# A change to a kernel

A Trainium2 kernel in Tile. Each change is traced through the code before it is run; then its result is given, and at the end why.

## The inputs

From the reference program:

~~~python
D_MODEL = 1024
BATCH = 1
SEQ = 1024
DEPTH = 1
CHUNK = 64
Q_BLOCK = 128
NORM_EPS = 1e-6
MLA_HEADS = 8
MLA_Q_RANK = 384
MLA_KV_RANK = 256
MLA_NOPE = 64
MLA_ROPE = 32
MLA_QK_DIM = MLA_NOPE + MLA_ROPE
MLA_V = 64
ROPE_THETA = 10000.0
FOX_HEADS = 8
FOX_HEAD_DIM = 64
FOX_WIDTH = FOX_HEADS * FOX_HEAD_DIM
SSM_HEADS = 16
SSM_HEAD_DIM = 64
SSM_INNER = SSM_HEADS * SSM_HEAD_DIM
SSM_GROUPS = 2
SSM_STATE = 128
SSM_CONV = 4
SSM_XBC = SSM_INNER + 2 * SSM_GROUPS * SSM_STATE
D_FF = 2816
FFN_CONV = 3
N_BRANCH = 3
MLA_OUT = MLA_HEADS * MLA_V
MLA_IN = MLA_Q_RANK + MLA_KV_RANK + MLA_ROPE
FOX_IN = 3 * FOX_WIDTH + FOX_HEADS
SSM_IN = SSM_INNER + SSM_XBC + SSM_HEADS
GATE_IN = N_BRANCH * D_MODEL
D_IN = MLA_IN + FOX_IN + SSM_IN + GATE_IN
kernel_name = "hybrid_mla_fox_ssd_gated_block"
~~~

The reference program's inputs, by name, type and shape:

~~~text
x: float32 [1, 1024, 1024]
positions: int32 [1, 1024]
norm_mix_g: float32 [1, 1024]
w_in: float32 [1, 1024, 7864]
b_gate: float32 [1, 3072]
mla_q_norm_g: float32 [1, 384]
mla_w_uq: float32 [1, 384, 768]
mla_kv_norm_g: float32 [1, 256]
mla_w_ukv: float32 [1, 256, 1024]
mla_q_gain: float32 [1, 96]
mla_k_gain: float32 [1, 96]
fox_q_gain: float32 [1, 64]
fox_k_gain: float32 [1, 64]
fox_b_f: float32 [1, 8]
ssm_conv_w: float32 [1, 4, 1536]
ssm_conv_b: float32 [1, 1536]
ssm_dt_bias: float32 [1, 16]
ssm_A_log: float32 [1, 16]
ssm_D: float32 [1, 16]
ssm_norm_g: float32 [1, 1024]
w_br_mla: float32 [1, 512, 1024]
w_br_fox: float32 [1, 512, 1024]
w_br_ssm: float32 [1, 1024, 1024]
w_out: float32 [1, 1024, 1024]
norm_ffn_g: float32 [1, 1024]
ffn_w_up: float32 [1, 1024, 5632]
ffn_conv_w: float32 [1, 3, 5632]
ffn_conv_b: float32 [1, 5632]
ffn_w_down: float32 [1, 2816, 1024]
~~~

## The kernel

This version passes the check below. Parts that the changes do not touch are left out, as marked.

~~~python
import math
from contextlib import ExitStack
import numpy as np
import concourse.bass as bass
import concourse.tile as tile
from concourse import mybir
from concourse.masks import make_identity
from concourse._compat import with_exitstack
F32 = mybir.dt.float32
F32R = mybir.dt.float32r
BF16 = mybir.dt.bfloat16
I32 = mybir.dt.int32
# ... lines 13 to 17 left out
P = 128
D = 1024
S = 1024
NT = S // P
# ... lines 22 to 29 left out
NFH = NFF // 2
# ... lines 31 to 33 left out
def block_kernel(ctx: ExitStack, tc: tile.TileContext, x, positions, norm_mix_g, w_in, b_gate,
# ... lines 35 to 39 left out
    V, A, G, T, SY = nc.vector, nc.scalar, nc.gpsimd, nc.tensor, nc.sync
    def TP(name, bufs, **kw):
        if kw.get("space") != DRAM:
            kw["reuse_waits"] = "tile"
        return tc.tile_pool(name=name, bufs=bufs, **kw)
# ... lines 45 to 71 left out
    wsum_d = scratch([NFH, P, 4, 512], "wsum_d")
# ... lines 73 to 79 left out
    G.affine_select(out=tri, in_=ones, compare_op=ALU.is_ge, fill=0.0, base=0,
                    pattern=[[1, P]], channel_multiplier=-1)
    strict = const([P, P], F32, "strict")
    G.affine_select(out=strict, in_=ones, compare_op=ALU.is_gt, fill=0.0, base=0,
                    pattern=[[-1, P]], channel_multiplier=1)
    mfox = const([P, P], BF16, "mfox")
    G.memset(mfox, 0.0)
    G.affine_select(out=mfox, in_=mfox, compare_op=ALU.is_ge, fill=NEG, base=0,
                    pattern=[[-1, P]], channel_multiplier=1)
# ... lines 89 to 101 left out
    def uid(s):
        cnt[0] += 1
        return f"{s}_{cnt[0]}"
# ... lines 105 to 127 left out
        for _ in range(3):
# ... lines 129 to 141 left out
        for _ in range(3):
# ... lines 143 to 161 left out
    def norm_root(spool, ss, on_pool=False, fix=lambda i: i):
        v = spool.tile([P, 1], F32, name=uid("nv"), tag="nv")
        fix(V.tensor_scalar(v, ss, 1.0 / D, EPS, op0=ALU.mult, op1=ALU.add))
# ... lines 165 to 193 left out
    pjp = ExitStack()
# ... lines 195 to 199 left out
    def rope_tables(rp):
        def rt():
            return rp.tile([P, NT, 16], F32, name=uid("rt"), tag="rt", bufs=8)
        def rts(a, m, b):
            o = rt()
            G.tensor_scalar(o, a, float(m), float(b), op0=ALU.mult, op1=ALU.add)
# ... lines 206 to 215 left out
        tc.keep_in_program_order(G.tensor_copy(pos_f, pos_i))
# ... lines 217 to 255 left out
        yield
        tc.keep_in_program_order(V.scalar_tensor_tensor(out=ra, in0=rc, scalar=-1.0, in1=rc, op0=ALU.mult, op1=ALU.max))
        tc.keep_in_program_order(A.activation(sin, rc, AF.Sin))
        tc.keep_in_program_order(A.activation(cos, ra, AF.Sin, bias=hpi, scale=-1.0))
    def columns(rp):
# ... lines 261 to 278 left out
        yield
# ... lines 280 to 285 left out
        for dst, srcs in ((pc_f1, (ffn_conv_w[:, 0, :], ffn_conv_w[:, 1, :])),
# ... lines 287 to 290 left out
            yield
# ... lines 292 to 296 left out
    pmla = ExitStack()
    chp = pmla.enter_context(TP("chp", 1, side="right"))
# ... lines 299 to 304 left out
    uqp = pmla.enter_context(TP("uqp", 1, side="right"))
    uqv = mla_w_uq[0].rearrange("(k p) c -> p k c", p=P)
    ukvv = mla_w_ukv[0].rearrange("(k p) c -> p k c", p=P)
    with ExitStack() as p0:
        mp = p0.enter_context(TP("mp0", 2))
        pa = ExitStack()
        ap_ = pa.enter_context(TP("ap", 2, side="right"))
        xts = []
        def load_x(t, fix=lambda i: i):
            xt = ap_.tile([P, D], F32, name=uid("xt"), tag="xt", bufs=3)
# ... lines 315 to 328 left out
        gmix = ap_.tile([P, D], F32, name="gmix", tag="gmix", bufs=1)
        row = ap_.tile([P, D], F32, name=uid("xn"), tag="xn")[0:1, :]
# ... lines 331 to 395 left out
        def compressed(t, p1, p2):
# ... lines 397 to 404 left out
            V.tensor_scalar(v[:, 0:1], ss[:, 0:1], 1.0 / 384, EPS, op0=ALU.mult, op1=ALU.add)
            V.tensor_scalar(v[:, 1:2], ss[:, 1:2], 1.0 / 256, EPS, op0=ALU.mult, op1=ALU.add)
# ... lines 407 to 427 left out
        def wsteps(pcs):
# ... lines 429 to 432 left out
            for hl, src in pcs:
# ... lines 434 to 436 left out
                if len(raws) > 6:
                    yield
                    one()
            while raws:
                yield
# ... lines 442 to 466 left out
        for t in range(NT):
# ... lines 468 to 470 left out
            if t == 1:
                next(tables)
            if t == 5:
                for _ in ustep:
                    pass
                step = wsteps([(parts(uk, k, c, 256), ukvv[:, k, c:c + 256])
                               for c in range(0, 1024, 256) for k in range(2)])
                next(step)
            if t == 6:
                next(tables, None)
                pa.close()
                ukp = pmla.enter_context(TP("ukp", 1, side="right"))
# ... lines 483 to 485 left out
                for _ in step:
                    pass
                vraws = []
                pvr = ExitStack()
                vrp = pvr.enter_context(TP("vrp", 1, side="right"))
# ... lines 491 to 497 left out
            if t >= 2:
                next(cols, None)
# ... lines 500 to 510 left out
            if 1 <= t <= 4:
                next(ustep, None)
                next(ustep, None)
    pw0 = ctx.enter_context(ExitStack())
# ... lines 515 to 520 left out
    pvr.close()
    with ExitStack() as pm:
# ... lines 523 to 528 left out
        def rope(eng, dst, src, c, s):
            a, b = src[:, :, 0:16], src[:, :, 16:32]
            t1, t2, t3, t4 = (mp.tile([P, 8, 16], F32, name=uid("rp"), tag=f"rp{i}", bufs=1) for i in range(4))
# ... lines 532 to 534 left out
            pin(eng.tensor_mul(t4, b, c))
            pin(eng.tensor_sub(dst[:, :, 0:16], t1, t2))
            pin(eng.tensor_add(dst[:, :, 16:32], t3, t4))
# ... lines 538 to 548 left out
        def kv_part(t, qn):
# ... lines 550 to 570 left out
            V.tensor_scalar(vq, ssq, 1.0 / 96, EPS, op0=ALU.mult, op1=ALU.add)
# ... lines 572 to 603 left out
        def pieces(h, l, srcs, shape):
            raws = []
            for i, (hs, ls, src) in enumerate(srcs):
# ... lines 607 to 609 left out
                if i > 0:
                    yield
                    split_here(*raws.pop(0))
            yield
# ... lines 614 to 624 left out
        def values():
            nonlocal step
            i = next(fxv)
            if i == NT:
                for _ in step:
                    pass
                vcols.append(v2)
            fox_values(i)
            next(step, None)
# ... lines 634 to 637 left out
        for t in range(NT):
# ... lines 639 to 647 left out
            next(step, None)
# ... lines 649 to 651 left out
            next(step, None)
# ... lines 653 to 661 left out
        for i in fxv:
            fox_values(i)
            next(step, None)
        for _ in step:
            pass
        units = 0
        def fx_bank():
            return acc("fx", "mv" if units % 3 == 2 else "mm")
# ... lines 670 to 675 left out
        for t in range(6):
# ... lines 677 to 680 left out
            units = t
            fx_head.append(fx_bank())
            fx_part(fx_head[t], t, 0, 4, lambda k: w0[0][:, k, :], lambda k: w0[1][:, k, :])
        units = 0
    pmla.close()
    pfl = ctx.enter_context(ExitStack())
    fpl = pfl.enter_context(TP("fill", 2, side="right"))
    w_first = [w0]
    for j in (2, 3):
        raw = fpl.tile([P, 2, 512], F32, name=uid("raw"), tag="wr")
        SY.dma_start(raw, w_inv[:, 2 * j:2 * j + 2, C_FQ:C_FQ + 512])
        w_first.append([fpl.tile([P, 2, 512], F32R, name=uid(n_), tag=n_) for n_ in ("wh", "wl")])
# ... lines 693 to 698 left out
    pf = ExitStack()
    fp = pf.enter_context(TP("fp", 1, side="right"))
# ... lines 701 to 705 left out
    yv, yn, e, rec, s_, s2, q_, mn = (ft(n) for n in ("yv", "yn", "e", "rec", "s_", "s2", "q_", "mn"))
# ... lines 707 to 711 left out
    V.tensor_mul(s_, e, rec)
    V.tensor_mul(s2, s_, s_)
    V.tensor_scalar_mul(q_, s2, 1.0 / 17)
    for c in (15, 13, 11, 9, 7, 5, 3):
        V.scalar_tensor_tensor(out=q_, in0=q_, scalar=1.0 / c, in1=s2, op0=ALU.add, op1=ALU.mult)
    V.scalar_tensor_tensor(out=q_, in0=q_, scalar=1.0, in1=s_, op0=ALU.add, op1=ALU.mult)
    V.tensor_scalar_max(mn[:, :, 8:24], yv[:, :, 8:24], 0.0)
    V.scalar_tensor_tensor(out=dt, in0=q_[:, :, 8:24], scalar=2.0, in1=mn[:, :, 8:24],
                           op0=ALU.mult, op1=ALU.add)
    lf = ft("lf", (P, NT, 8))
    V.tensor_scalar_min(mn[:, :, 0:8], yv[:, :, 0:8], 0.0)
    V.scalar_tensor_tensor(out=lf, in0=q_[:, :, 0:8], scalar=-2.0, in1=mn[:, :, 0:8],
                           op0=ALU.mult, op1=ALU.add)
    def gate_sums():
# ... lines 726 to 728 left out
        yield
# ... lines 730 to 738 left out
        yield
# ... lines 740 to 766 left out
        yield
# ... lines 768 to 777 left out
        yield
# ... lines 779 to 781 left out
        yield
        pt = tps([P, P])
        T.transpose(pt, cum, ident)
        ct = fp.tile([P, P], F32, name="ct", tag="ct")
        A.activation(ct, pt, AF.Copy)
        SY.dma_start(cum_d, ct)
    down_k, down_stores = iter(range(NFH)), []
# ... lines 789 to 808 stand in the diff
        kp = pin
        b = lambda hl, half, k: f32(hl[half][:, k:k + 2, :])
        stage = lambda: fpl.tile([P, 2, 512], F32, name=uid("Tf"), tag="t4", bufs=4)
        fine = lambda t, k, u: split_here(t[0][:, k:k + 2, :], t[1][:, k:k + 2, :], u)
        us = []
        for k in (0, 2):
            u = stage()
            us.append(u)
            kp(V.tensor_sub(u, b(hnl, 1, k + 4), b(hnl, 1, k)))
# ... lines 818 to 823 stand in the diff
            yield
        for i, k in enumerate((0, 2)):
            u = us[i]
            T4f.append(stage())
            kp(V.tensor_sub(T4f[-1], b(hnh, 0, k + 4), u))
            kp(V.tensor_add(T4f[-1], T4f[-1], b(hnl, 0, k + 4)))
# ... lines 830 to 832 left out
            yield
        for i in range(2):
            split_here(*T4p[i], T4f[i])
            yield
    gates = [(b, j) for b in (1, 0, 2) for j in range(NK)]
    GP = 1
    def gate_cols(b, j):
        return w_inv[:, :, C_G + b * D + j * P:C_G + b * D + j * P + P]
    def pair_gates(n):
        return gates[2 + 2 * (n - 6):4 + 2 * (n - 6)]
    def conv_raws(pool, tag):
        return [pool.tile([P, NK, P], F32, name=uid("wr"), tag=tag, bufs=2) for _ in range(2)]
    def conv_load(n, tiles):
# ... lines 846 to 849 left out
        for t, e in zip(tiles, srcs):
            SY.dma_start(t, e)
        return tiles
# ... lines 853 to 858 left out
    def conv_first():
        r = conv_load(0, conv_raws(fpl, "wr"))
        hl = lambda: [fpl.tile([P, NK, P], F32R, name=uid(n_), tag=n_) for n_ in ("wh", "wl")]
        yield
        S_ = [fpl.tile([P, NK, P], F32, name=uid("S"), tag="t4", bufs=4) for _ in range(2)]
        conv_sums(*r, *S_)
        yield
# ... lines 866 to 872 left out
        yield
# ... lines 874 to 876 left out
        def tile(self, shape, dt, name, tag):
            i = self.tags.setdefault(tag, len(self.tags))
            self.turn[tag] = j = 1 - self.turn.get(tag, 1)
            c0 = 16 * (2 * i + j)
            t = self.flat[:, c0:c0 + 16]
            return t if dt is F32 else t.bitcast(dt)
    with ExitStack() as px:
        xp = px.enter_context(TP("xp", 2))
        xs_ = Columns(small)
        def load_part(w, n, j, c0):
            if n == 0:
                raw = fpl.tile([P, 2, 512], F32, name=uid("raw"), tag="wr")
# ... lines 889 to 894 left out
            elif j < 2:
# ... lines 896 to 898 left out
            else:
                hl = [fpl.tile([P, 2, 512], F32R, name=uid(n_), tag=n_) for n_ in ("wh", "wl")]
# ... lines 901 to 914 left out
        def qk_pair(ps, ss):
            v = xs_.tile([P, 16], F32, name=uid("fv8"), tag="fv8")
            kp = pin
            kp(V.tensor_scalar(v, ss, 1.0 / 64, EPS, op0=ALU.mult, op1=ALU.add))
            r = xs_.tile([P, 16], F32, name=uid("fr8"), tag="fr8")
            rsqrt(xs_, r, v, 16, kp)
            for i, p in enumerate(ps):
# ... lines 922 to 924 left out
                yield qn
        def qk_out(qn, which, t):
# ... lines 927 to 930 left out
            sh = xp.tile([P, 4, P], F32R, name=uid("fsh"), tag="fsh")
            sl = xp.tile([P, 4, P], F32R, name=uid("fsl"), tag="fsl")
            A.activation(sh, pt, AF.Copy, scale=col)
            V.scalar_tensor_tensor(out=sl, in0=pt, scalar=col, in1=f32(sh), op0=ALU.mult, op1=ALU.subtract)
            for dst, st in zip(((fq_h, fq_l), (fk_h, fk_l))[which], (sh, sl)):
# ... lines 936 to 942 stand in the diff
        behind, parts_ = [], []
        rows4 = lambda hl, k0=0: tuple([e[:, k0 + k, :] for k in range(4)] for e in hl)
        halves = lambda hl: (lambda k: hl[0][:, k, :], lambda k: hl[1][:, k, :])
        pieces4 = lambda ps: (lambda k: ps[k // 2][0][:, k % 2, :], lambda k: ps[k // 2][1][:, k % 2, :])
        z11, z21 = (rows4((hnh[0], hnl[0]), k) for k in (0, 4))
# ... lines 948 to 968 left out
        def make_s2(p):
            r1 = z_raw(2 * p, 1, fpl, "wr", 2)
# ... lines 971 to 997 left out
        steps = []
        for name, make in (("S2", make_s2), ("S1", make_s1), ("S4", make_s4), ("S3", make_s3), ("22", make_22)):
            st_, fi_ = combo(name, make)
            for p in range(2):
                steps.append((st_, p))
                steps.append((fi_, p))
        todo = iter(steps)
        def prepare(n_):
            for _ in range(n_):
                e = next(todo, None)
                if e:
                    e[0](e[1])
        for n, (which, c0) in enumerate(chunks[:2]):
# ... lines 1011 to 1020 stand in the diff
                    parts_.pop(0)()
                p = fx_head[t] if units < 6 else fx_bank()
                fx_part(p, t, 4 if units < 6 else 0, NK, wh, wl)
                units += 1
                if len(behind) > 2:
                    qk_out(*behind.pop(0))
                if t % 2 == 0:
                    ss = xs_.tile([P, 16], F32, name=uid("fss"), tag="fss")
                    qk_sum(p, ss[:, 0:8])
                    p_even = p
# ... lines 1031 to 1037 stand in the diff
                        pass
                    pf.close()
                    t23 = pt23.enter_context(TP("t23", 1, side="right"))
# ... lines 1041 to 1047 stand in the diff
        T1_ = w0_tiles()
        T4p = [[fpl.tile([P, 2, 512], F32R, name=uid(n_), tag=n_) for n_ in ("wh", "wl")] for _ in range(2)]
        first_c = conv_first()
        zT1, zT2, zT3 = (rows4(e) for e in (T1_, T2_, T3_))
        zT4 = tuple([T4p[k // 2][i][:, k % 2, :] for k in range(4)] for i in range(2))
        X, Y, bank = [None] * 4, [None] * 4, [None] * 4
# ... lines 1054 to 1072 left out
        for q, (name, a, first, fn) in enumerate((
# ... lines 1074 to 1080 left out
            for t in range(4):
# ... lines 1082 to 1086 left out
                    g_ = wts(name)
                if first:
                    bank[t] = fx_bank()
                    units += 1
                z_product(bank[t], a, t, g_, first)
# ... lines 1092 to 1098 stand in the diff
                    next(first_c, None)
                next(token3, None)
                if q == 4 and t == 0:
                    bridge_raw = xp.tile([P, 2, 512], F32, name=uid("raw"), tag="raw", bufs=3).rearrange(
                        "p a (b c) -> p (a b) c", c=P)
# ... lines 1104 to 1109 left out
        for g in (token3, first_c):
            for _ in g:
                pass
        b_, j_ = gates[0]
        for half in range(2):
            p = fx_bank()
            units += 1
# ... lines 1117 to 1122 left out
            A.activation(g, p, AF.Tanh, bias=pc_g[:, 8 * b_ + j_:8 * b_ + j_ + 1], scale=0.5)
            SY.dma_start(g_d[b_][j_][:, 512 * half:512 * half + 512], g)
    pjp.close()
    def behind_(ins, other):
        tc.add_manual_dep(ins.ins, other.ins.name,
                          mybir.DependencyInfo(mybir.DependencyClass.NoSync, mybir.DependencyReason.DATA),
                          reason="behind")
        return ins
    def load_w(pool, src, nk=NK, behind=None):
# ... lines 1132 to 1135 left out
        i, _ = split(h, l, raw)
        if behind is not None:
            behind_(i, behind)
        return h, l
    with ExitStack() as pc_:
        cvp = pc_.enter_context(TP("cvp", 1))
        psp = pc_.enter_context(TP("psc", 1, space=PSUM))
        keepc = tc.keep_in_program_order
# ... lines 1144 to 1148 left out
        def c_hl():
            c_turn[0] += 1
            pool, bufs = (cvp, 1) if c_turn[0] % 3 == 0 else (fpl, 2)
# ... lines 1152 to 1169 left out
        def c_tmp(name, bufs=1):
            return cvp.tile([P, 512], F32, name=uid(name), tag=name, bufs=bufs)
        def conv(j, c):
            a = fpl.tile([P, S], F32, name=uid("ca"), tag="t4", bufs=4)
            A.activation(a, c, AF.Identity, bias=pc_g[:, 72 + j:73 + j], scale=pc_g[:, 60 + j:61 + j])
            for d in (1, 2, 3):
                w = pc_g[:, 24 + 12 * (3 - d) + j:25 + 12 * (3 - d) + j]
                V.scalar_tensor_tensor(out=a[:, d:], in0=c[:, :S - d], scalar=w, in1=a[:, d:],
                                       op0=ALU.mult, op1=ALU.add)
# ... lines 1179 to 1185 left out
        Xs = [c_tmp("X", 2) for _ in range(2)]
# ... lines 1187 to 1194 left out
        for n in range(last_n + 1):
            if n > 0:
                ri, rj = nxt
                if n < last_n:
                    nxt = conv_load(n + 1, conv_raws(*((cvp, "wr2") if n % 2 == 0 else (fpl, "wr"))))
                else:
                    raw_b = conv_raws(*((cvp, "wr2") if n % 2 == 0 else (fpl, "wr")))[0]
# ... lines 1202 to 1210 left out
            a0, b0, c0_, d0 = (c_bank() for _ in range(4))
# ... lines 1212 to 1232 left out
            cv = fpl.tile([P, S], F32, name=uid("cv"), tag="t4", bufs=4)
            if n < 6:
                A.activation(cg[:, 0:512], a0, AF.Copy)
            else:
                r0, r1 = (8 * b_ + j_ for b_, j_ in pair_gates(n))
# ... lines 1238 to 1245 left out
            else:
                A.activation(cg[:, 512:], cg[:, 512:], AF.Tanh, bias=pc_g[:, r0:r0 + 1], scale=0.5)
                A.activation(cv, cv, AF.Tanh, bias=pc_g[:, r1:r1 + 1], scale=0.5)
                for (b_, j_), t in zip(pair_gates(n), (cg, cv)):
                    SY.dma_start(g_d[b_][j_], t)
# ... lines 1251 to 1254 left out
        b_, j_ = gates[1]
        g = fpl.tile([P, S], F32, name=uid("gb"), tag="t4", bufs=4)
        for half in range(2):
# ... lines 1258 to 1264 left out
            A.activation(g[:, hs], p, AF.Tanh, bias=pc_g[:, 8 * b_ + j_:8 * b_ + j_ + 1], scale=0.5)
        SY.dma_start(g_d[b_][j_], g)
    pt23.close()
    order0.__exit__(None, None, None)
    psg = ctx.enter_context(ExitStack())
# ... lines 1270 to 1273 left out
    def later(us, fn, eng=None, cost=(0.0, 0.0), after=None):
        if sim[0] is not None:
            return sim[0].late(us, fn, eng, cost, after)
# ... lines 1277 to 1286 left out
    def force(h):
        if isinstance(h, Task):
            assert h.start is not None
        elif h is not None and any(e is h for e in queue):
            run_until(h[0])
    class Task:
        def __init__(self, eng, cost, fn, after=(), est=0.0, order=(9, 0), rings=(), name=None):
            self.eng, (self.pace, self.cost), self.fn = eng, cost, fn
            self.after, self.est, self.order, self.rings = [t for t in after if t is not None], est, order, rings
            self.name = name
            self.start = self.done = None
# ... lines 1298 to 1310 left out
    f_t4 = Ring(fpl, [P, S], F32, "t4", 4)
    f_wr, f_wh, f_wl = (Ring(fpl, [P, NK, P], d, n, 2) for n, d in (("wr", F32), ("wh", F32R), ("wl", F32R)))
    f_ps = [Ring(psf, [P, 512], F32, "mm", 1)]
    f_half = [0]
    def pin(ins):
        return ins if sim[0] is not None else tc.keep_in_program_order(ins)
    def fill_load(c0, now=False):
        raw, rl = f_wr.get()
        SY.dma_start(raw, w_inv[:, :, c0:c0 + P])
        h, _ = f_wh.get()
        l, _ = f_wl.get()
# ... lines 1322 to 1333 left out
    def all_fill():
        blocks = [(b, j, C_G + b * D + j * P) for b, j in gates[2 + 2 * GP:]]
        f_left[0] = 10.4 * len(blocks)
        nxt = fill_load(blocks[0][2], True)
        for n, (kind, j, c0) in enumerate(blocks):
# ... lines 1339 to 1341 left out
            yield [rl[0], f_t4.owner()]
            u, ul = f_t4.get()
            for half in range(2):
                f_half[0] += 1
                yield [f_ps[f_half[0] % len(f_ps)].owner()]
                ps, pl = f_ps[f_half[0] % len(f_ps)].get()
                hs = slice(512 * half, 512 * half + 512)
                for k in range(NK):
# ... lines 1350 to 1353 left out
                    if (k + 1) % grain[0] == 0 and k < NK - 1:
                        yield 0.65 * grain[0]
# ... lines 1356 to 1359 left out
                if half == 1:
                    ul[0] = later(wait + 2.0, lambda u=u, g=g_d[kind][j]: SY.dma_start(g, u), "D", (0.3, 5.0), [pl[0]])
                t_h = clk[0]
                yield 0.65 * grain[0]
                for _ in range(4):
                    if sim[0] is None and len(f_ps) == 1 and clk[0] - t_h < 1.5 + 0.65 * grain[0]:
                        yield 0.0
# ... lines 1367 to 1370 left out
    def advance(gen):
        c = next(gen, None)
        while isinstance(c, list):
            for h in c:
                force(h)
            c = next(gen, None)
# ... lines 1377 to 1386 left out
    def merge(streams, fill_us):
# ... lines 1388 to 1391 left out
        while st:
            s_ = min(st, key=prog)
            if s_[0] is fill and s_[2] >= s_[1] - 0.65:
                owed[0] -= s_[2]
                st.remove(s_)
                continue
            if held:
                v = [e for e in st if e[0] in tp_next]
                if v and prog(v[0]) <= prog(s_) + 0.15:
                    s_ = v[0]
                else:
                    flush()
            c = advance(s_[0])
            if c == 0.0:
                rest = [e for e in st if e is not s_ and not (e[0] is fill and e[2] >= e[1] - 0.65)]
                if rest:
                    s_ = min(rest, key=prog)
                    c = advance(s_[0])
            if c is None:
                st.remove(s_)
            else:
                s_[2] += c
    class Head:
        pass
# ... lines 1416 to 1444 left out
    class Sim:
# ... lines 1446 to 1455 left out
        def add(self, t):
            left = [d for d in t.after if d.start is None]
            t.left = len(left)
            for d in left:
                self.waits.setdefault(id(d), []).append(t)
            if t.eng != "P" and not left:
                self.ready[t.eng].append(t)
            return t
        def late(self, us, fn, eng, cost, after):
            self.count += 1
            est = self.now.start + us if after is None else 0.0
            return self.add(Task(eng, cost, fn, after or (), est, (5, self.count)))
        def est(self, t):
            if t.left:
                return None
            e = max([t.est] + [d.done + LATE for d in t.after])
            for r, _ in t.rings:
# ... lines 1473 to 1502 left out
        def fill_ready(self):
            while self.gen is not None:
                if any(h is not None and isinstance(h, Task) and h.start is None for h in self.blocked):
                    return None
                e = max([0.0] + [h.done + LATE for h in self.blocked if isinstance(h, Task)])
# ... lines 1508 to 1511 left out
        def fill_step(self, start):
            t = Task("P", (0.0, 0.0), lambda: None)
# ... lines 1514 to 1519 left out
            while True:
                c_ = next(self.gen, None)
# ... lines 1522 to 1524 left out
                if isinstance(c_, list):
                    self.blocked = [h for h in c_ if h is not None]
                    if any(isinstance(h, Task) and (h.start is None or h.done + LATE > start) for h in self.blocked):
                        if self.now.pace:
                            pass
# ... lines 1530 to 1535 left out
        def pick_pe(self):
# ... lines 1537 to 1546 left out
            if self.gen is not None and not any(isinstance(h, Task) and h.start is None for h in self.blocked):
                fe = max([f] + [h.done + LATE for h in self.blocked if isinstance(h, Task)])
            if t0 is not None:
                behind = self.used < self.total * min(1.0, self.worked / self.work) + self.lead
                if fe is None or (fe > t0 + 0.02 if behind else t0 < fe + SLACK):
# ... lines 1552 to 1556 left out
        def run(self, more):
            while True:
# ... lines 1559 to 1570 left out
                st, _, e, x = min(c, key=lambda k: k[:2])
# ... lines 1572 to 1574 left out
                elif x[1] is None:
# ... lines 1576 to 1583 left out
            return
    class Rel:
        def __init__(self, bufs):
            self.bufs, self.rel = bufs, []
    def cost_s(jp, n=3):
# ... lines 1589 to 1594 stand in the diff
        atp = pt__.enter_context(TP("atp", 2))
        psp = pt__.enter_context(TP("psa", 1, space=PSUM))
        PM, TH = 8, 4
        o_acc = psp.tile([P, 2, 256], F32, name="o", tag="o")
        r_s, r_tp, r_o, r_pm, r_th = Rel(2), Rel(2), Rel(2), Rel(PM), Rel(TH)
# ... lines 1600 to 1605 left out
        class Row:
            pass
        def row_tasks(sm, hd, i, last_t, seq):
            o, n = heads[hd], i + 1
            r = Row()
# ... lines 1611 to 1614 left out
            def chunk(ci):
# ... lines 1616 to 1628 left out
                return Task("P", (c, c + 0.17), fn, (), loaded_at[hd] if ci == 0 else 0.0, (3, seq),
# ... lines 1630 to 1639 left out
            m = Task("V", (d - 0.09, d), f_max, [ss[-1]], 0.0, (2, seq))
            d = 0.35 + 0.000835 * cols
            e = Task("A", (d - 0.115, d), f_exp, [m], 0.0, (2, seq), [(r_pm, last_t)])
            rc = Task("V", (0.07, 0.16), lambda: V.reciprocal(r.rs[:, 1:2], r.rs[:, 0:1]), [e], 0.0, (1, seq))
            d = 0.27 + 0.00084 * cols
            r.norm = Task("G", (d - 0.025, d), lambda: G.tensor_scalar(r.p[:, 0:cols], r.p[:, 0:cols], r.rs[:, 1:2], 0.0,
                                                                      op0=ALU.mult, op1=ALU.add), [rc], 0.0, (1, seq))
            ss[0].rings = [(r_s, e)]
            for t in (*ss, m, e, rc, r.norm):
                sm.add(t)
            sm.streams["S"] += ss
            r.first, r.last = ss[0], ss[-1]
            return r
        def unit_tasks(sm, hd, jp, seq):
            o = heads[hd]
            rows_, ts = [], []
            half = o_acc[:, jp % 2, :]
            n = jp + 1
            t_objs = [Task("P", (0, 0), None, (), 0.0, (2, seq)) for _ in range(n)]
            for i in (2 * jp, 2 * jp + 1):
                rows_.append(row_tasks(sm, hd, i, t_objs[-1], 2 * seq + i % 2))
# ... lines 1661 to 1667 left out
            st = Row()
            o1 = Task("A", (0.27, 0.38), f_o1, (), 0.0, (0, seq))
            o2 = Task("V", (0.33, 0.41), f_o2, [o1], 0.0, (0, seq))
            for kp in range(n):
# ... lines 1672 to 1675 left out
                x = Row()
# ... lines 1677 to 1698 left out
                t.fn, t.after = f_t, [r.norm for r in rows_]
# ... lines 1700 to 1702 left out
                h = Task("A", (d - 0.11, d), f_h, [t], 0.0, (1, seq))
                d = 0.12 + 0.00108 * off
                l = Task("V", (d - 0.09, d), f_l, [h], 0.0, (0, seq))
                c = 0.48 if full else 0.42
                v = Task("P", (c, c + 0.17), f_v, [l], 0.0, (0, seq), [(r_o, o2)] if kp == 0 else ())
                h.rings = [(r_th, v)]
                t.rings = [(r_tp, l)]
                for y in (t, h, l, v):
                    sm.add(y)
                sm.streams["T"].append(t)
                sm.streams["V"].append(v)
            o1.after = [v]
            for y in (o1, o2):
                sm.add(y)
            return rows_, v
        with tc.manual_schedule(engines={mybir.EngineType.PE, mybir.EngineType.Activation, mybir.EngineType.DVE,
                                         mybir.EngineType.Pool}):
            work = 227.0
            sm = Sim(fill, 86, work, 2.0)
            sim[0] = sm
            ends = {}
            def head(hd, at):
                heads[hd] = load_head(atp, *names[hd])
                load_values(atp, heads[hd])
                loaded_at[hd] = at
            def make(hd):
                for jp in range(4):
                    rows_, v = unit_tasks(sm, hd, jp, 4 * hd + jp)
                    ends[hd] = (rows_[-1].last, v)
                if hd + 2 < 16:
                    s_, v_ = ends[hd]
                    sm.add(Task("D", (0.3, 0.3), lambda hd=hd: head(hd + 2, sm.now.start + 8.0), [s_, v_], 0.0, (0, hd)))
            made = [0]
            def more(q=None):
# ... lines 1737 to 1742 stand in the diff
            more()
# ... lines 1744 to 1749 stand in the diff
    scaled = [None]
    ys_stores = []
    pfr = ExitStack()
    frp = pfr.enter_context(TP("frp", 1, side="right"))
    with ExitStack() as ps__:
# ... lines 1755 to 1765 left out
        def load_xs(o, c):
            o.xs = frp.tile([P, 2, 512], F32, name=uid("xs"), tag=f"ws{c % 2}").rearrange(
# ... lines 1768 to 1771 left out
        def ssd_a(o, c):
# ... lines 1773 to 1775 left out
            xT = pool.tile([P, D], F32, name=uid("xT"), tag="xT", bufs=1)
            for g in range(2):
# ... lines 1778 to 1781 left out
                yield 0.44
            yield 0.0
# ... lines 1784 to 1805 left out
            yield 0.65
            o.E = []
            for q in range(4):
# ... lines 1809 to 1817 left out
                yield 0.0
        def state3(ps, a, g, b, hs):
            for i, (a_, b_) in enumerate(((a[0], b[0]), (a[0], b[1]), (a[1], b[0]))):
                T.matmul(ps, a_[:, g, :], b_[:, hs, :], start=i == 0, stop=i == 2)
        def ssd_b(o, c, prev):
            zt, _ = f_t4.get()
            SY.dma_start(zt, z_d[c * P:c * P + P, :])
            st = lambda n: psp.tile([P, 512], F32, name=uid(n), tag="st", bufs=2)
            if c + 1 < NT:
# ... lines 1827 to 1837 left out
                yield 1.38
            for q in range(4):
                if q % 2 == 0:
                    py = psp.tile([P, 8, 64], F32, name=uid("py"), tag="py", bufs=2)
# ... lines 1842 to 1847 left out
                yield 0.9
                if q == 1 and prev is not None:
# ... lines 1850 to 1856 left out
                    yield 1.38
# ... lines 1858 to 1864 left out
            sq = pool.tile([P, D], F32, name=uid("ysq"), tag="ysq", bufs=1)
            A.activation(sq, yf, AF.Square, accum_out=ss)
            v = pool.tile([P, 1], F32, name=uid("yv1"), tag="yv1")
            G.tensor_scalar(v, ss, 1.0 / D, EPS, op0=ALU.mult, op1=ALU.add)
# ... lines 1869 to 1871 left out
        def ssd_c(o, c):
            yf = o.y.rearrange("p h d -> p (h d)")
            for g in range(2):
# ... lines 1875 to 1878 left out
                yield 0.44
                if g == 0 and c + 1 < NT:
                    yield 0.0
            ys_stores.append(SY.dma_start(ys_d[:, :, c * P:c * P + P].rearrange("j p s -> p j s"), o.yT))
        with tc.manual_schedule(engines={mybir.EngineType.PE}):
# ... lines 1884 to 1899 left out
            for _ in range(4):
                if advance(fill) is None:
                    break
    mix.close()
    with ExitStack() as pe_:
        wsp = pe_.enter_context(TP("wsp", 1, side="right"))
# ... lines 1906 to 1909 left out
        while advance(fill) is not None:
            pass
# ... lines 1912 to 1915 left out
        def ws_tiles():
            return [(frp, wsp)[i // 2].tile([P, 2, 512], F32, name=uid("ws"), tag=f"ws{i % 2}") for i in range(4)]
# ... lines 1918 to 1923 left out
        def out_half(b, j, half, g, ps):
            hs = slice(512 * half, 512 * half + 512)
            m = merged[j][:, hs]
            V.scalar_tensor_tensor(out=m if b == 1 else g[:, hs], in0=g[:, hs], scalar=1.0, in1=ps,
                                   op0=ALU.add, op1=ALU.mult)
# ... lines 1929 to 1937 left out
        for b, wsrc, nk in ((1, w_br_fox, 4), (0, w_br_mla, 4), (2, w_br_ssm, 8)):
# ... lines 1939 to 1941 left out
            for k in range(nk):
# ... lines 1943 to 1946 left out
                if b == 1 and k < 2:
                    raw = frp.tile([P, 2, 512], F32, name=uid("ar"), tag=f"ws{k}").rearrange("p a s -> p (a s)")
                else:
                    raw = fpl.tile([P, S], F32, name=uid("ar"), tag="t4", bufs=4)
# ... lines 1951 to 1959 left out
                        behind_(e[0], scaled[0])
                        if k == 1:
                            gate_behind[0] = e[0]
                            run_until(clk[0] + 100.0)
                ah.append(h)
# ... lines 1965 to 1971 stand in the diff
                if (b, j) == (0, 4):
                    early_raw = [t.rearrange("p a s -> p (a s)") for t in ws_tiles()]
                    for k in range(4):
                        SY.dma_start(early_raw[k], ys_d[k])
                if b == 0 and j >= 4:
                    early.append(ssm_operand(j - 4, early_raw[j - 4]))
                wh, wl = load_w(fpl, wv[:, :, j * P:j * P + P], nk, (scaled, gate_behind)[j][0] if b == 1 and j < 2 else None)
                g = fpl.tile([P, S], F32, name=uid("gl"), tag="t4", bufs=4)
# ... lines 1980 to 1984 left out
                for half, k0, k1 in parts:
                    hs = slice(512 * half, 512 * half + 512)
                    for k in range(k0, k1):
                        for i, (w_, a_) in enumerate(((wh, ah), (wh, al), (wl, ah))):
                            T.matmul(pss[half], w_[:, k, :], a_[k][:, hs], start=k == 0 and i == 0,
# ... lines 1990 to 1993 left out
    pfr.close()
    psg.close()
    fp3 = ctx.enter_context(TP("fill3", 1, side="right"))
    turn = [0]
    def whl():
        turn[0] += 1
        pool, bufs = (fp3, 1) if turn[0] % 3 == 0 else (fpl, 2)
        return [pool.tile([P, NK, P], F32R, name=uid(n), tag=n, bufs=bufs) for n in ("wh", "wl")]
    pt3 = ExitStack()
    t3p = pt3.enter_context(TP("t3p", 1, side="right"))
# ... lines 2004 to 2006 left out
    def norm2(t, xt):
        xn = fpl.tile([P, D], F32, name=uid("xn"), tag="t4", bufs=4)
# ... lines 2009 to 2011 left out
        V.tensor_scalar(v, ss, 1.0 / D, EPS, op0=ALU.mult, op1=ALU.add)
# ... lines 2013 to 2041 left out
    def raws(i, home=None):
        out_ = []
        for h, j in enumerate((i, i + NFF)):
            raw = home[h] if home else fpl.tile([P, NK, P], F32, name=uid("wr"), tag="wr", bufs=2)
# ... lines 2046 to 2051 left out
    def halves(raw, n=NK, behind=None):
# ... lines 2053 to 2056 left out
        i, _ = split(h, l, raw)
        if behind is not None:
            behind_(i, behind)
# ... lines 2060 to 2073 left out
    po_ = ExitStack()
    ops = [po_.enter_context(TP(f"op{i}", 1)) for i in range(5)]
    wov = w_out[0].rearrange("(k p) c -> p k c", p=P)
    oh, ol = [], []
    for nh in range(2):
        hl = []
        for kk in range(2):
            h, l = (ops[4 if nh else 2 * kk + i].tile([P, 4, 512], F32R, name=uid(n), tag=f"{n}{nh}{kk}")
                    for i, n in enumerate(("woh", "wol")))
            hl.append((h, l))
            for k in range(0, 4, 2):
                late = nh == 0 and kk == 1
                raw = fpl.tile([P, 2, 512], F32, name=uid("raw"), tag="t4" if late else "wr", bufs=4 if late else 2)
                SY.dma_start(raw, wov[:, 4 * kk + k:4 * kk + k + 2, 512 * nh:512 * nh + 512])
                if nh == 0:
                    for i in range(2):
                        e = split(h[:, k + i, :], l[:, k + i, :], raw[:, i, :])
                    if kk == 0 and k == 2:
                        pass
# ... lines 2093 to 2097 left out
    gff = bcast(norm_ffn_g[0], D, "gff", xrp)
    x2r = [None] * NT
    first = []
    units = [(t, nh) for nh in range(2) for t in range(3)] + [(t, nh) for t in range(3, NT) for nh in range(2)]
    head = [psp.tile([P, 512], F32, name=uid("wo"), tag="up", bufs=6) for _ in range(3)]
# ... lines 2103 to 2109 left out
    for t, nh in units:
        ns = slice(512 * nh, 512 * nh + 512)
        if nh == 0 and 4 <= t < 4 + FIRST:
# ... lines 2113 to 2121 left out
            else:
                raw = fpl.tile([P, NK, P], F32, name=uid("wr"), tag="t4", bufs=4)
                SY.dma_start(raw, upv[:, :, pairs[n] * P:pairs[n] * P + P])
                first.append(halves(raw) if n < 3 else raw)
        if nh == 0:
            x2r[t] = xrp.tile([P, D], F32, name=uid("x2"), tag="x2", bufs=3)
# ... lines 2128 to 2140 left out
    a_ = []
    for n in range(3):
        a_.append(bank("ua"))
        product(a_[n], first[n], 0, *B11)
    norm2(NT - 1, x2r[NT - 1])
    po_.close()
    pcb = ExitStack()
# ... lines 2148 to 2158 left out
    def first_copy(n):
        c_ = upb.tile([P, S], F32, name=uid("cg"), tag="cg", bufs=FIRST)
        pin(A.activation(c_[:, 512:], a_[n], AF.Copy))
        done_.append(c_)
    def second_copy(n):
        pin(A.activation(done_[n][:, 0:512], a_[n], AF.Copy))
    for n in range(3):
        first_copy(n)
    for n in range(3):
        product(a_[n], first[n], 4, *B21, first=False)
        second_copy(n)
    first[3] = halves(first[3])
    a_.append(bank("ua"))
    product(a_[3], first[3], 0, *B11)
# ... lines 2173 to 2179 left out
    product(a_[3], first[3], 4, *B21, first=False)
# ... lines 2181 to 2190 left out
    def tmp(name, bufs=1):
# ... lines 2192 to 2201 left out
    for n, i in enumerate(pairs):
# ... lines 2203 to 2206 left out
        else:
            hA = halves(ri, behind=e5_last if n == FIRST + 1 else None)
# ... lines 2209 to 2215 left out
        else:
            S12, S34 = sums(ri, rj, V if n == 1 else G)
            hS12 = halves(S12, behind=e7_ if n == 2 else None)
# ... lines 2219 to 2249 left out
        cv = fpl.tile([P, S], F32, name=uid("cv"), tag="t4", bufs=4)
# ... lines 2251 to 2257 left out
        def fir(j, c, other=None):
            a = fpl.tile([P, S], F32, name=uid("fa"), tag="t4", bufs=4)
# ... lines 2260 to 2262 left out
            for d in (1, 2):
                w = pc_f1[:, 44 * (2 - d) + j:44 * (2 - d) + j + 1]
                V.scalar_tensor_tensor(out=a[:, d:], in0=c[:, :S - d], scalar=w, in1=a[:, d:],
                                       op0=ALU.mult, op1=ALU.add)
# ... lines 2267 to 2279 left out
    wd = ffn_w_down[0].rearrange("(r p) c -> r p c", p=P)
    steps = ("P1", "P2", "P5", "P6", "P3", "P7", "P4")
    wsrc = {"P1": lambda k: wd[k, :, 0:512], "P2": lambda k: wd[k + NFH, :, 0:512],
            "P5": lambda k: wsum_d[k, :, 0, :], "P6": lambda k: wsum_d[k, :, 1, :],
            "P3": lambda k: wd[k + NFH, :, 512:], "P7": lambda k: wsum_d[k, :, 2, :],
            "P4": lambda k: wsum_d[k, :, 3, :]}
# ... lines 2286 to 2291 left out
    def load_step(n):
        name, k = steps[n // NFH], n % NFH
        early = n < EARLY
        if early:
            h, l = (e.rearrange("p k s -> p (k s)") for e in whl())
            raw = fpl.tile([P, S], F32, name=uid("dr"), tag="wr" if n < 2 else "t4", bufs=2 if n < 2 else 4)
# ... lines 2298 to 2314 left out
        elif name == "P6":
            G.tensor_sub(src[:, 0:512], src[:, 0:512], x0)
        elif name == "P3":
            G.tensor_sub(x0, x0, kept[k][:, 0:512])
        elif name == "P7":
# ... lines 2320 to 2323 left out
    pcb.close()
    pt3.close()
    phn.close()
# ... lines 2327 to 2346 left out
    for pi, name in enumerate(steps):
# ... lines 2348 to 2353 left out
        for k in range(NFH):
# ... lines 2355 to 2362 left out
            if pi == len(steps) - 1 and NFH - LAST <= k:
# ... lines 2364 to 2374 left out
        for m in range(4):
            if name == "P1":
                A.activation(X_[m], ps[m], AF.Copy)
            elif name == "P6":
                V.tensor_add(X_[m], ps[m], X_[m])
            elif name == "P5":
                A.activation(Y_[m], ps[m], AF.Copy)
            elif name == "P2":
                V.tensor_add(res[m], ps[m], res[m])
                store(res[m], m, *rc)
            elif name == "P3":
# ... lines 2386 to 2388 left out
            elif name == "P7":
# ... lines 2390 to 2397 left out
_INS = ['x', 'positions', 'norm_mix_g', 'w_in', 'b_gate', 'mla_q_norm_g', 'mla_w_uq', 'mla_kv_norm_g',
        'mla_w_ukv', 'mla_q_gain', 'mla_k_gain', 'fox_q_gain', 'fox_k_gain', 'fox_b_f', 'ssm_conv_w',
        'ssm_conv_b', 'ssm_dt_bias', 'ssm_A_log', 'ssm_D', 'ssm_norm_g', 'w_br_mla', 'w_br_fox',
        'w_br_ssm', 'w_out', 'norm_ffn_g', 'ffn_w_up', 'ffn_conv_w', 'ffn_conv_b', 'ffn_w_down']
# ... lines 2402 to 2420 left out
~~~

## The check

Each version is built for the chip and then run in the instruction-level simulator with its race detector on. The run must end, and the outputs must be finite and agree with the reference within bounds. A version can fail by a data race, a semaphore race, a deadlock, NaN or inf, wrong values, a read of memory that it has not written, or a refusal by the build. The simulator fills memory that was never written with NaN and refuses most reads of bytes that still belong to an earlier tile. Tile gives a tile its slot at its first write; tiles of one tag take their slots in the order in which the code first writes them, while other ready work may be reordered; a deadlock over slots is found when the kernel is built. The race detector takes semaphore waits and drains, with what follows from them, as order. Queue order serves between TensorE's matmuls and transposes, except in the row-tile case below; on another engine it does not order a compute instruction's write after an earlier compute instruction's read, whatever the distance. It also counts as data races, when nothing orders them, two engines on one PSUM bank and 32-partition quadrant, reads included; two matmuls from different row tiles of one tiling mode into one bank and quadrant; and two Pool instructions in which different Q7 cores both read or both write the same 16 partitions, the cores being counted from each operand's start partition. A wait on an engine's compute instruction covers its earlier compute instructions. Most reads of SBUF or PSUM bytes last written under another tensor's name are refused, padding included.

## Change 1, to the kernel above

~~~diff
--- before.py
+++ after.py
@@ -789,20 +789,31 @@
     def down_flush():
         while down_stores:
             down_stores.pop(0)()
-    def down_sums(tiles):
+    def down_sums(tiles, steps=False):
         down_flush()
         k = next(down_k)
         w1, w2, s12, s34 = tiles
         for w, r in ((w1, k), (w2, k + NFH)):
-            tc.keep_in_program_order(SY.dma_start(
-                w, ffn_w_down[0, r * P:r * P + P, :].rearrange("p (b c) -> p b c", b=2)))
-        G.tensor_sub(s12[:, 0, :], w1[:, 1, :], w1[:, 0, :])
-        G.tensor_sub(s34[:, 0, :], w2[:, 1, :], w1[:, 1, :])
-        G.tensor_sub(s12[:, 1, :], w2[:, 1, :], s12[:, 0, :])
-        G.tensor_sub(s34[:, 1, :], w2[:, 0, :], s12[:, 1, :])
-        for c, s_ in ((0, s12), (2, s34)):
-            down_stores.append(lambda c=c, s_=s_: tc.keep_in_program_order(
-                SY.dma_start(wsum_d[k, :, c:c + 2, :], s_)))
+            i = SY.dma_start(w, ffn_w_down[0, r * P:r * P + P, :].rearrange("p (b c) -> p b c", b=2))
+            if not steps:
+                tc.keep_in_program_order(i)
+        def ops():
+            if steps:
+                yield
+            for d_, a_, b_ in ((s12[:, 0, :], w1[:, 1, :], w1[:, 0, :]), (s34[:, 0, :], w2[:, 1, :], w1[:, 1, :]),
+                               (s12[:, 1, :], w2[:, 1, :], s12[:, 0, :]), (s34[:, 1, :], w2[:, 0, :], s12[:, 1, :])):
+                G.tensor_sub(d_, a_, b_)
+                if steps:
+                    yield
+            for c, s_ in ((0, s12), (2, s34)):
+                down_stores.append(lambda c=c, s_=s_: tc.keep_in_program_order(
+                    SY.dma_start(wsum_d[k, :, c:c + 2, :], s_)))
+            if steps:
+                yield
+        if steps:
+            return ops()
+        for _ in ops():
+            pass
     pt23 = ExitStack()
     T4f = []
     def token_sums():
@@ -818,6 +829,7 @@
             kp(V.tensor_add(u, u, b(hnh, 1, k + 4)))
             kp(V.tensor_sub(u, u, b(hnh, 1, k)))
             fine(T3_, k, u)
+            yield
             kp(V.tensor_add(u, u, b(hnh, 0, k)))
             kp(V.tensor_add(u, u, b(hnl, 0, k)))
             fine(T2_, k, u)
@@ -936,7 +948,6 @@
                 dv_ = dst.rearrange("(a b) d s -> b d a s", b=2)
                 for b in range(2):
                     SY.dma_start(dv_[b, 0:64, :, t * P:(t + 1) * P], f32(st[64 * b:64 * b + 64, :, :]))
-        DOWN_FOX = (1, 4, 7)
         chunks = [(0, C_FQ), (1, C_FQ + 512), (3, C_Z)]
         w = w_first
         sums = gate_sums()
@@ -1011,10 +1022,6 @@
             wh, wl = getter(w, n, 0), getter(w, n, 1)
             w = []
             for t in range(NT):
-                if units in DOWN_FOX:
-                    down_sums([fpl.tile([P, 2, 512], F32, name=uid("ws"), tag="t4", bufs=4) for _ in range(4)])
-                elif units == DOWN_FOX[-1] + 3:
-                    down_flush()
                 if t % 2 == 0:
                     parts_.append(load_part(w, n + 1, t // 2, chunks[n + 1][1]))
                 if len(parts_) > 1 or t > 4 and parts_:
@@ -1031,7 +1038,7 @@
                 else:
                     qk_sum(p, ss[:, 8:16])
                     behind += [(qn, which, t - 1 + i) for i, qn in enumerate(qk_pair((p_even, p), ss))]
-                if units >= 6 and n * NT + t < 11:
+                if units >= 8 and n * NT + t < 11:
                     next(sums, None)
                 if n * NT + t == 11:
                     for _ in sums:
@@ -1041,7 +1048,7 @@
                     T3_, T2_ = ([t23.tile([P, 4, 512], F32R, name=n_ + e, tag=n_ + e) for e in "hl"]
                                 for n_ in ("T3", "T2"))
                     token3 = token_sums()
-                if n * NT + t > 11 and n * NT + t <= 11 + 2:
+                if n * NT + t > 11 and n * NT + t <= 11 + 4:
                     next(token3, None)
                 if n * NT + t > 12:
                     prepare(1)
@@ -1092,7 +1099,7 @@
                 fn(t)
                 if parts_:
                     parts_.pop(0)()
-                if behind:
+                if behind and (q or t or len(behind) > 3):
                     qk_out(*behind.pop(0))
                 prepare(1)
                 if q == 5 and t in (0, 2):
@@ -1589,6 +1596,8 @@
         return sum(n * max(b - a, 256) / 2400 for i in (2 * jp, 2 * jp + 1) for a, b in row_chunks(i)) + 0.1
     def cost_v(jp):
         return 0.88 * jp + 0.33 + 0.39
+    pds = ExitStack()
+    dsp = pds.enter_context(TP("dsp", 1, side="right"))
     ORDER = "VTS"
     SLACK = 0.15
     with ExitStack() as pt__:
@@ -1737,6 +1746,22 @@
                 if made[0] < 16 and made[0] in heads:
                     make(made[0])
                     made[0] += 1
+            def down_chain(at, after):
+                x = Row()
+                def f_load():
+                    x.t = [dsp.tile([P, 2, 512], F32, name=uid("ws"), tag=f"ws{i}") for i in range(4)]
+                    x.ops = down_sums(x.t, True)
+                    next(x.ops)
+                ts = [Task("D", (0.6, 6.0), f_load, after, at, (9, 0))]
+                for _ in range(4):
+                    ts.append(Task("G", (1.35, 1.45), lambda: next(x.ops), [ts[-1]], 0.0, (9, 0)))
+                ts.append(Task("D", (0.6, 4.0), lambda: (next(x.ops), down_flush()), [ts[-1]], 0.0, (9, 0)))
+                for t in ts:
+                    sm.add(t)
+                return ts[-1]
+            d_ = None
+            for i in range(6):
+                d_ = down_chain(8.0 + 45.0 * i, [d_] if d_ else [])
             head(0, 1.0)
             head(1, 6.0)
             more()
@@ -1744,6 +1769,7 @@
             sm.run(more)
             clk[0] = max(sm.free.values())
             sim[0] = None
+        pds.close()
     FILL_SSD = [(f_left[0] - 6.0 - 23.0) / 8] * 8 + [12.0, 24.5]
     pw0.close()
     f_ps.append(Ring(psg.enter_context(TP("psfill2", 1, space=PSUM)), [P, 512], F32, "mm", 1))
@@ -1965,7 +1991,7 @@
                 al.append(l)
             wv = wsrc[0].rearrange("(k p) c -> p k c", p=P)
             for j in range(NK):
-                if (b, j) in ((1, 1), (1, 3), (1, 5), (1, 7), (0, 1), (2, 1), (2, 3), (2, 5)):
+                if (b, j) in ((1, 4), (0, 0), (2, 1), (2, 3), (2, 5)):
                     down_sums(ws_tiles())
                 elif (b, j) in ((0, 3), (2, 6)):
                     down_flush()
~~~

### Trace

1. The hunks in order.
 - `down_sums` gains `steps`. With it the loads are unpinned and a generator `ops()` is returned. Tiles w1, w2, s12, s34; DRAM `wsum_d`.
 - `token_sums` gains one `yield` per trip of its first loop (u in tag "t4"; T3_, T2_).
 - `DOWN_FOX` and its calls inside the FOX loop go ("t4" tiles).
 - The `gate_sums` start moves from `units >= 6` to `units >= 8`.
 - The `token3` window grows from 2 to 4 trips.
 - `behind` skips a pop at q = t = 0 unless more than three entries wait.
 - Pool "dsp" is opened on the right: four tags, one buffer each, [P, 2, 512] F32.
 - `down_chain` adds six chains of tasks to the Sim; `pds.close()` follows the run.
 - The output stage calls `down_sums` at five (b, j) instead of eight.

2. Is each row of `wsum_d` written exactly once? D_FF = 2816 gives 22 blocks of 128, so NFH = 11 and `down_k` yields 0 to 10. Before: units 1, 4, 7 give three calls and the list gives eight, 11 in all. After: six chains and (1,4), (0,0), (2,1), (2,3), (2,5), again 11. `next(down_k)` neither runs out nor leaves a row, provided all six chains run. The last has start time 8 + 45·5 = 233 against `work = 227.0`. Only part of `Sim.run` is printed; the shown selection is a `min` over candidates, and no shown line ends the run by time. The exact exit test is left out.

3. Does the generator step line up with the tasks? `f_load` calls `down_sums(x.t, True)`: `down_flush()` finds nothing, k is taken, two loads are issued, and `ops()` is returned unstarted. `next(x.ops)` stops at the first `yield`. Each of the four "G" tasks then runs one `G.tensor_sub` and stops. The last "D" task resumes after the fourth yield, appends two stores, meets the final `yield`, so no StopIteration, and `down_flush()` issues both. `x` is local to each `down_chain` call and k local to each `down_sums` call, so late lambdas see their own values. `steps` and `ops` are local and do not touch the outer names.

4. Is the arithmetic unchanged? The tuple gives s12[0] = w1[1] − w1[0], s34[0] = w2[1] − w1[1], s12[1] = w2[1] − s12[0], s34[1] = w2[0] − s12[1]: the four old lines in their old order. With `steps=False` the `for _ in ops()` loop runs all four and appends the stores at once, and the loads remain pinned. Values agree.

5. Who writes and reads the dsp slots? w1 is ws0, w2 ws1, s12 ws2, s34 ws3. Loads write ws0 and ws1 whole; subs read them, and write both halves of ws2 and ws3 before the stores read them. The operands are SBUF F32 for Pool, all starting at partition 0, so core k keeps partitions 16k to 16k+15; no cross-core sharing arises. The third sub reads what the first wrote on the same engine; Tile puts the dependency in. Each chain's loads depend in the Sim on the previous chain's store task, and the real reuse waits are Tile's. Chain 1's load into ws0 needs chain 0's subs 1 and 2; its write of ws2 needs chain 0's store. Both lie earlier in program order.

6. Can this form a cycle? Pool is in manual order and SP is not. The subs of chain i wait on its loads, the loads on chain i−1's subs, its store on its own subs. The two stores of each flush are pinned among themselves in emission order, all edges pointing backwards. An unpinned SP load moved ahead still waits only on earlier work. No cycle is found.

7. Is `dsp` closed properly? It opens before `pt__`, on the right; `atp` gives no side, so it is on the default one. `pds.close()` comes after `sm.run(more)`, before `pw0.close()` and before `frp` opens on the right. Nothing right-sided is printed between them, so the stack order holds. The closing leaves its last store in flight, but `reuse_waits="tile"` makes later occupants wait. The new space is 4 · 4096 = 16 KiB per partition; the total in that phase cannot be formed, since several pools are left out.

8. Are T3_ and T2_ complete when read? `token3` is made at index 11. The `next` calls fall at 12, 13, 14, 15, and 15 is the last index of two chunks of eight. The first loop now yields twice for each of two k: call 1 writes T3_ for k = 0, call 2 T2_, call 3 T3_ for k = 2, call 4 T2_. So the fifth call, at q = 0, t = 0, starts the T4f loop exactly as before, and `T4p` exists by the time of `split_here(*T4p[i], T4f[i])`. "t4" then holds u0, u1, T4f[0], T4f[1]: four of four buffers, all splits of `token_sums` done at q = 0, t = 3, before `conv_first` asks for S_ at q = 5. Removing the FOX tiles only empties the tag earlier.

9. Does `gate_sums` still finish? `units` has been incremented, so `units >= 8` begins at index 7; indices 7 to 10 give four calls, and at 11 `for _ in sums` drains the rest before `pf.close()`. `cum_d` is written in the same generator, so its readers are unaffected.

10. Does `behind` drain? In the z loop nothing is appended; only the first pop may be skipped. Q-trips number four each over several q (q reaches 5), at least 20 further pops, far more than the handful waiting. The held `qn` tiles are released at most one trip later, and no new one is printed wanting their slots there.

11. Output stage: are "ws" slots free of pending stores? At (1,4) the earlier `ws{k}` raws of b = 1 have been split. At (0,0) `down_flush()` first emits the stores of (1,4), then loads the new tiles, whose slots come only at first write. (0,3) flushes (0,0); (0,4) takes `early_raw`. (2,1), (2,3), (2,5) flush in turn and (2,6) flushes the last, so all eleven rows reach `wsum_d` before the FFN reads it. The dropped flush at unit 10 had only the removed stores to serve.

12. Weighing: no certain fault stands. The riskiest new access is a later chain's load into dsp ws0 and its sub into ws2 while earlier subs and stores may run; the dependency `[d_]` with Tile's slot waits closes it. What stays open is the 16 KiB of room and the unseen exit of `Sim.run`. The forecast is a pass.

Verdict before the run: it passes the check (chance of passing: 83 in 100).

### Result

The version passed the check.

## Why change 1 passed

A near version produced NaN or inf:

~~~text
NonfiniteError: wsum_d_91 has 65536 nan elements, 100%
~~~

From that version to this one:

~~~diff
--- before.py
+++ after.py
@@ -1756,5 +1756,5 @@
                 for _ in range(4):
                     ts.append(Task("G", (1.35, 1.45), lambda: next(x.ops), [ts[-1]], 0.0, (9, 0)))
-                ts.append(Task("D", (0.6, 4.0), down_flush, [ts[-1]], 0.0, (9, 0)))
+                ts.append(Task("D", (0.6, 4.0), lambda: (next(x.ops), down_flush()), [ts[-1]], 0.0, (9, 0)))
                 for t in ts:
                     sm.add(t)
~~~

Each chain must resume the generator from `down_sums(x.t, True)` six times, because `ops()` with `steps` yields six times: once at the start, once after each of the four `G.tensor_sub` calls, and once after the stores are appended. `f_load` does the first `next(x.ops)`, the four "G" tasks do the second to fifth, and the last "D" task must do the sixth. Only that sixth call reaches `down_stores.append(...)`.

In the near version the last task is bare `down_flush`. The generator stays parked at the yield after the fourth subtraction, `down_stores` is empty, and the flush issues no DMA. The six chains take k = 0 to 5, so those rows of `wsum_d` are never written.

The message fits: 65536 is 128 · 512, one piece `wsum_d[k, :, c, :]`, all NaN, as the simulator fills unwritten memory. It does not name k; a piece of the first of these rows to be read is likely. The line `lambda: (next(x.ops), down_flush())` appends both stores and then issues them. The deciding rule is the code's: a generator's statements run only when it is resumed past the yield before them.

On a chip. No chip run of this version is shown, and a pass in the simulator leaves that open.

The trace in hindsight. Step 3 decided it: it follows `next(x.ops)` to the appended stores and the flush. One count there is off: the last task "resumes after the fourth yield". That is the fourth yield of the loop but the fifth of the generator, and the sixth `next` runs the stores; the conclusion stands. Step 12 ranks dsp slot reuse as riskiest, whereas the near version broke at the step count that step 3 closed. The 11 rows, the five remaining output-stage calls and the 16 KiB recount correctly. Steps 2, 7, 10 and 11 rest partly on left-out lines: the exit of `Sim.run`, the space total, the rest of the z loop, and the splits of the earlier raws. The pass settles the first two doubts for this run.

To carry over. When straight-line code becomes a generator driven by scheduled tasks, count its yields against every `next`, and check that the statements after the last working yield, here the store registration, are reached before the flush.
